# A change to a kernel

A Trainium2 kernel in raw Bass. Each change is traced through the code before it is run; then its result is given, and at the end why.

## The inputs

From the reference program:

~~~python
D_MODEL = 2048
BATCH = 1
SEQ = 256
DEPTH = 2
N_MIXERS = 2
GRID_W = 64
NORM_EPS = 1e-6
MLSTM_HEADS = 4
MLSTM_V_DIM = D_MODEL // MLSTM_HEADS
MLSTM_QK_DIM = MLSTM_V_DIM // 2
MLSTM_CHUNK = 128
MLSTM_F_BIAS_LO = 3.0
MLSTM_F_BIAS_HI = 6.0
MLSTM_IN = 2 * MLSTM_HEADS * MLSTM_QK_DIM + 2 * MLSTM_HEADS * MLSTM_V_DIM + 4 * MLSTM_HEADS
ATTN_HEAD_DIM = 128
ATTN_Q_HEADS = D_MODEL // ATTN_HEAD_DIM
ATTN_KV_HEADS = 4
ATTN_GROUPS = ATTN_Q_HEADS // ATTN_KV_HEADS
ATTN_Q_BLOCK = 128
ROPE_THETA = 10000.0
ATTN_IN = (ATTN_Q_HEADS + 2 * ATTN_KV_HEADS) * ATTN_HEAD_DIM
PEER_HEADS = 8
PEER_N_KEYS = 128
PEER_EXPERTS = PEER_N_KEYS ** 2
PEER_TOPK = 16
PEER_QUERY_DIM = 256
PEER_HALF = PEER_QUERY_DIM // 2
PEER_TOKEN_BLOCK = 128
PEER_V_SCALE = PEER_HEADS ** -0.5
kernel_name = "hybrid_mlstm_axialgqa_peer_encoder"
_drawn_inputs = setup_inputs
def setup_inputs(seed: int = 0) -> dict:
    key = jax.random.key(seed)
    ks = jax.random.split(key, 17)
    n_a = (DEPTH + N_MIXERS - 1) // N_MIXERS
    n_b = DEPTH // N_MIXERS
    f32 = jnp.float32
    nrm = lambda k, shape, scale: jax.random.normal(k, shape, f32) * scale
    gain = lambda k, shape: 1.0 + 0.05 * jax.random.normal(k, shape, f32)
    nq = ATTN_Q_HEADS * ATTN_HEAD_DIM
    f_bias = jnp.linspace(MLSTM_F_BIAS_LO, MLSTM_F_BIAS_HI, MLSTM_HEADS, dtype=f32)
    base = jnp.array([0.0, 1.0, 0.0, 1.0], f32)[:, None] * f_bias[None, :]
    return {
        'x': nrm(ks[0], (BATCH, SEQ, D_MODEL), 1.0),
        'ln_mix': gain(ks[1], (DEPTH, D_MODEL)),
        'ln_ffn': gain(ks[2], (DEPTH, D_MODEL)),
        'mlstm_w_in': nrm(ks[3], (n_a, D_MODEL, MLSTM_IN), D_MODEL ** -0.5),
        'mlstm_gate_bias': base[None] + nrm(ks[4], (n_a, 4, MLSTM_HEADS), 0.1),
        'mlstm_head_norm': gain(ks[5], (n_a, MLSTM_HEADS, MLSTM_V_DIM)),
        'mlstm_w_out': nrm(ks[6], (n_a, MLSTM_HEADS * MLSTM_V_DIM, D_MODEL), (MLSTM_HEADS * MLSTM_V_DIM) ** -0.5),
        'attn_w_in': nrm(ks[7], (n_b, D_MODEL, ATTN_IN), D_MODEL ** -0.5),
        'attn_q_norm': gain(ks[8], (n_b, ATTN_HEAD_DIM)),
        'attn_k_norm': gain(ks[9], (n_b, ATTN_HEAD_DIM)),
        'attn_w_out': nrm(ks[10], (n_b, nq, D_MODEL), nq ** -0.5),
        'peer_wq': nrm(ks[11], (DEPTH, D_MODEL, PEER_HEADS * PEER_QUERY_DIM), D_MODEL ** -0.5),
        'peer_k1': nrm(ks[12], (DEPTH, PEER_N_KEYS, PEER_HALF), PEER_HALF ** -0.5),
        'peer_k2': nrm(ks[13], (DEPTH, PEER_N_KEYS, PEER_HALF), PEER_HALF ** -0.5),
        'peer_u': nrm(ks[14], (DEPTH, PEER_EXPERTS, D_MODEL), D_MODEL ** -0.5),
        'peer_v': nrm(ks[15], (DEPTH, PEER_EXPERTS, D_MODEL), PEER_V_SCALE),
    }
def setup_inputs(seed=0):
    import zlib
    import numpy as np
    out = dict(_drawn_inputs(seed))
    spreads = {}
    factors = {'attn_q_norm': 4.857, 'attn_k_norm': 4.643}
    for name, (base, spread) in spreads.items():
        noise = np.random.default_rng([zlib.crc32(name.encode()), seed]).standard_normal(out[name].shape)
        drawn = base * np.exp(spread * noise) if base else spread * noise
        out[name] = __import__('jax').numpy.asarray(drawn.astype(out[name].dtype))
    for name, factor in factors.items():
        out[name] = (out[name] * factor).astype(out[name].dtype)
    return out
~~~

## The kernel

This version passes the check below. Parts that the changes do not touch are left out, as marked.

~~~python
import concourse.bass as bass
from concourse import mybir
from contextlib import ExitStack
import numpy as np
F32 = mybir.dt.float32
F32R = mybir.dt.float32r
U32 = mybir.dt.uint32
ALU = mybir.AluOpType
ACT = mybir.ActivationFunctionType
AX = mybir.AxisListType
P = 128
GRID_W = 64
EPS = 1e-6
ROPE_THETA = 10000.0
MASKED = -1e30
GELU_C = float(np.sqrt(2.0 / np.pi))
GELU_A = 0.044715
C_ID, C_IOTA, C_POW = 0, 128, 144
C_COS = C_POW + 8
C_SIN = C_COS + 256
C_KEPT = C_SIN + 128
M_TRI, M_ONES, M_MASK = 0, 256, 384
M_SEL = M_MASK + 4 * 256
M_ALL = M_SEL + 8 * 128
C_TRI, C_ONES, C_MASK, C_SEL = (C_KEPT + m for m in (M_TRI, M_ONES, M_MASK, M_SEL))
C_ALL = C_KEPT + M_ALL
# ... lines 27 to 54 left out
    def __init__(self, eng, sem):
        self.eng, self.sem, self.n, self.loop = eng, sem, 0, 0
    def did(self, ins):
        self.n += 1
        ins.then_inc(self.sem, 1)
        return self.loop + self.n
    def need(self, count):
        self.eng.wait_ge(self.sem, count)
def trunk_kernel(nc, consts, x, ln_mix, ln_ffn, m_w_in, m_gate_bias, m_head_norm, m_w_out,
                 a_w_in, a_q_norm, a_k_norm, a_w_out, wq, k1T, k2T, u_tab, v_tab, out):
    D = x.shape[-1]
    KT = D // P
    NB = x.shape[1] // P
    T = NB * P
    M_HEADS, M_V = m_head_norm.shape[1:]
    M_QK = M_V // 2
    NQK, NV = M_HEADS * M_QK, M_HEADS * M_V
    DH = a_q_norm.shape[-1]
    A_HEADS = a_w_out.shape[1] // DH
    A_KV = (a_w_in.shape[2] // DH - A_HEADS) // 2
    HEADS = wq.shape[2] // (2 * P)
    TOPK = 16
    CH = 512
    QK = KT // 4
    SLOT = QK * CH
    NU, NVS = 4, 8
    UNITS = NB * HEADS
    assert SLOT == D and NB == 2 and T == 256 and M_V == CH and DH == P
    with ExitStack() as ctx:
        def sb(name, cols, dt=F32, rows=P):
            return ctx.enter_context(nc.sbuf_tensor(name, [rows, cols], dt))
        placed = {}
        def sb_placed(name, cols):
            placed[name] = -(-nc.sbuf_base // 32) * 32
            return sb(name, cols)
        def parts_in(name, cols, host, at=0):
            return nc.alloc_sbuf_tensor_at(name, [P, cols], F32R, offset=placed[host] + 4 * at)
        def sem(name):
            return ctx.enter_context(nc.semaphore(name))
# ... lines 94 to 105 left out
        ident = const[:, C_ID:C_ID + P]
# ... lines 107 to 110 left out
        actT = actT_sb[:, :].rearrange("p (k t) -> p k t", t=T)
# ... lines 112 to 122 left out
        EXPERTS = u_tab.shape[1]
        u_rows, v_rows = (t.rearrange("l e d -> (l e) d") for t in (u_tab, v_tab))
        banks = [ctx.enter_context(nc.psum_tensor(f"bank{i}", [P, CH], F32)) for i in range(8)]
        acc, trb, mis = banks[0:4], banks[4:6], banks[6:8]
# ... lines 127 to 144 left out
        s_full, s_used, p_ready = sem("s_full"), sem("s_used"), sem("p_ready")
        h_full, h_out, msh_ready, rh_ready, h_ready = (sem(n) for n in ("h_full", "h_out", "msh_ready", "rh_ready", "h_ready"))
        sq_ready, msq_ready, rq_ready, qk_ready = (sem(n) for n in ("sq_ready", "msq_ready", "rq_ready", "qk_ready"))
        as_full, amax_ready, ap_ready, an_ready, o_full, o_hi, o_out = (sem(n) for n in ("as_full", "amax_ready", "ap_ready", "an_ready", "o_full", "o_hi", "o_out"))
        wq_landed = [sem("wq_landed0"), sem("wq_landed1")]
        wq0_landed = [sem("wq0_landed0"), sem("wq0_landed1")]
        rq_full, rq_out, rt_full, rt_out, sc_full, sc_out = (sem(n) for n in ("rq_full", "rq_out", "rt_full", "rt_out", "sc_full", "sc_out"))
        top_ready, gexp_ready, idx_ready, idx_taken = (sem(n) for n in ("top_ready", "gexp_ready", "idx_ready", "idx_taken"))
        u_landed = [sem(f"u_landed{s}") for s in range(NU)]
        v_landed = [sem(f"v_landed{s}") for s in range(NVS)]
        u_used = sem("u_used")
        v_used = sem("v_used")
        tanh_in, tanh_out, w_ready, diag_ready = sem("tanh_in"), sem("tanh_out"), sem("w_ready"), sem("diag_ready")
# ... lines 158 to 163 left out
        def m_D(u):
            return mproj[:, u // 8, (u % 8) * T:(u % 8 + 1) * T]
# ... lines 166 to 185 left out
        taken = [0]
        def tile(cols, dt=F32):
            taken[0] += cols
            assert taken[0] <= 3072
            t = shared[:, taken[0] - cols:taken[0]]
            return t.bitcast(dt) if dt is not F32 else t
        q_nat, q_T, onehot = tile(2 * 2 * P), tile(2 * 2 * P), tile(512)
        scur, srep, cand, crep = tile(2 * P), tile(2 * P), tile(256), tile(256)
        t_val, t_idx, t_idf = tile(32), tile(32, U32), tile(32)
        c_top, c_pos, c_ab, sel_if = tile(16), tile(16, U32), tile(32, U32), tile(32)
        negmax, g_exp, g_sum, g_rec, gate_next, gate_cur = tile(1), tile(16), tile(1), tile(1), tile(16), tile(16)
        idx_next = sb("idx_next", 16, U32)
        idx_cur = [sb("idx_cur0", 16, U32), sb("idx_cur1", 16, U32)]
        dots, e_x2, e_t, e_in, e_th, e_p, e_w = (tile(16) for i in range(7))
        diag = [sb(f"diag{i}", P) for i in range(4)]
        u_slot, v_slot = ring[0:NU], ring[NU:NU + NVS]
        FIRST_QUERY_SLOT = 4
        wq0_slot = [v_slot[FIRST_QUERY_SLOT + i].rearrange("p (k n) -> p k n", n=2 * P) for i in range(2)]
        GR = {}
# ... lines 205 to 209 left out
        def group_filled(pe, g):
            return tr_full[g % 2]
        def wait_bank(pe, g):
            if g >= 2:
                pe.wait_ge(tr_out[g % 2], g // 2)
        def wait_groups(eng, first, n):
            for par in range(2):
                last = max((g for g in range(first, first + n) if g % 2 == par), default=None)
                if last is not None:
                    eng.wait_ge(tr_out[par], last // 2 + 1)
        def copy_group(eng, copy, g, dst, cols=512, rows=P):
            eng.wait_ge(tr_full[g % 2], g // 2 + 1)
            src = trb[g % 2][0:rows, 0:cols]
            if len(dst.shape) == 3:
                src = src.rearrange("p (k t) -> p k t", t=dst.shape[2])
            copy(dst, src).then_inc(tr_out[g % 2], 1)
        def norm_dst(g, of=None):
            b, q = g // 4, g % 4
            return (actT if of is None else of)[:, 4 * q:4 * q + 4, b * P:(b + 1) * P]
        SPLIT = {name: 8 * i for i, name in enumerate(("n0", "h", "n2"))}
        def hi_groups(act, copy, name, groups):
            for g in groups:
                at = GR[name] + g
                act.wait_ge(tr_full[at % 2], at // 2 + 1)
                copy(norm_dst(g, actT_hi), trb[at % 2][:, :].rearrange("p (k t) -> p k t", t=P)).then_inc(tr_hi, 1)
        def lo_groups(dve, name, groups):
            for g in groups:
                at = GR[name] + g
                dve.wait_ge(tr_hi, SPLIT[name] + g + 1)
                nc.vector.tensor_tensor(norm_dst(g, actT_lo), trb[at % 2][:, :].rearrange("p (k t) -> p k t", t=P),
                                        norm_dst(g, actT_hi).bitcast(F32), ALU.subtract).then_inc(tr_out[at % 2], 1)
        def hi_weights(act, c, quarters):
            for j in quarters:
                act.wait_ge(w_landed[j], c * 16 + 16)
                nc.scalar.copy(w_hi_of[j], ring[j]).then_inc(w_hi, 1)
        def lo_weights(eng, ops, c, quarters):
            for j in quarters:
                eng.wait_ge(w_hi, c * 4 + (j + 1))
                ops.tensor_tensor(w_lo_of[j], ring[j], w_hi_of[j].bitcast(F32), ALU.subtract).then_inc(w_lo[j], 1)
        def qkT_dst(g):
            return m_qkT[:, 2 * g:2 * g + 2, :]
        GROUPS = [(k, k + 4) for k in range(0, TOPK, 4)]
        LAST_GROUPS = GROUPS[:2] + [(k, k + 1) for k in range(8, TOPK)]
        EXTRA = len(LAST_GROUPS) - len(GROUPS)
        W_CH = {"m_in": (0, 12), "m_out": (12, 4), "a_in": (16, 6), "a_out": (22, 4)}
        M_CHUNKS = 16
        ALL_CHUNKS = 26
        waits_passed = {"pool": sem("pool_waits_passed"), "dve": sem("dve_waits_passed")}
        def settle(eng):
            eng.sem_inc(waits_passed["pool" if eng is pool_engine[0] else "dve"], 1)
        pool_engine = [None]
        block = ctx.enter_context(nc.Block())
        @block.sync
        def _(sp):
            sp.dma_start(xb[0], x[0, 0:P, :]).then_inc(x_in[0], 16)
            sp.dma_start(const[:, :], consts[:, 0:C_KEPT]).then_inc(consts_in, 16)
            sp.dma_start(gain[:, :], ln_mix[0].partition_broadcast(P)).then_inc(gain_in, 16)
            sp.dma_start(xb[1], x[0, P:2 * P, :]).then_inc(x_in[1], 16)
            sp.dma_start(w_gate[:, :].rearrange("p (k n) -> p k n", n=16),
                         m_w_in[0, :, 2 * NQK + 2 * NV:].rearrange("(k p) n -> p k n", p=P)).then_inc(wg_in, 16)
            sp.dma_start(bias[:, :], m_gate_bias[0].rearrange("t h -> (t h)").partition_broadcast(P)).then_inc(wg_in, 16)
            def load_chunks(w, first, n):
                with sp.Fori(0, n) as c:
                    for j in range(4):
                        sp.wait_ge(w_used, c * 4 + (4 * first + j + 1))
                        src = w[j * CH:(j + 1) * CH, bass.ds(c * CH, CH)]
                        sp.dma_start(ring[j].rearrange("p (k n) -> p k n", n=CH),
                                     src.rearrange("(k p) n -> p k n", p=P)).then_inc(w_landed[j], 16)
            def load_queries(l):
                keys = [k1T, k2T]
                for i in range(2):
                    if l:
                        sp.wait_ge(sc_out, HEADS + 1)
                    sp.dma_start(keysT[:, i * P:(i + 1) * P], keys[i][l]).then_inc(keys_in, 16)
                half = D // 2
                def load(h, slots=wq_slot, landed=wq_landed):
                    for i in range(2):
                        sp.dma_start(slots[i], wq[l, i * half:(i + 1) * half, bass.ds(h * (2 * P), 2 * P)]
                                     .rearrange("(k p) n -> p k n", p=P)).then_inc(landed[i], 16)
                load(0, wq0_slot, wq0_landed)
                load(1)
                with sp.Fori(2, HEADS) as h:
                    sp.wait_ge(rq_full, h + (l * (HEADS + 1) + 1))
                    load(h)
            load_chunks(m_w_in[0], *W_CH["m_in"])
            load_chunks(m_w_out[0], *W_CH["m_out"])
            sp.wait_ge(h_ready, 8)
            load_queries(0)
            for i, g in enumerate((a_q_norm, a_k_norm)):
                sp.dma_start(qkgain[:, i * P:(i + 1) * P], g[0].partition_broadcast(P)).then_inc(qkg_in, 16)
            sp.wait_ge(u_used, NU + UNITS * TOPK)
            load_chunks(a_w_in[0], *W_CH["a_in"])
            load_chunks(a_w_out[0], *W_CH["a_out"])
            sp.wait_ge(o_full, A_HEADS)
            load_queries(1)
            sp.wait_ge(x_out, 4 * (NB + 1))
            sp.dma_start(out[0, 0:P, :], xb[0]).then_inc(stored, 16)
            for n in range(4):
                sp.wait_ge(x_out, 4 * (NB + 1) + n + 1)
                sp.dma_start(out[0, P:2 * P, n * CH:(n + 1) * CH], xb[1][:, n * CH:(n + 1) * CH]).then_inc(stored, 16)
            sp.wait_ge(stored, 16 * 5)
        @block.gpsimd
        def _(pool):
# ... lines 313 to 315 left out
            def rsqrt_of(out_, in_, n):
                return nc.gpsimd.tensor_tensor(out_, in_, minus_half[:, 0:n], ALU.pow)
            def norm(s, blocks=range(NB)):
                for b in blocks:
                    pool.wait_ge(ms_ready, 2 * s + b + 1)
                    rsqrt_of(rstd[:, b:b + 1], ms[:, b:b + 1], 1).then_inc(rstd_ready, 1)
            def gathers(l):
                pool.wait_ge(w_used, 4 + 4 * (M_CHUNKS if l == 0 else ALL_CHUNKS))
                if l:
                    pool.wait_ge(acc_out, 4 + 2 * ALL_CHUNKS)
                def unit(gu, par, first=False):
                    pool.wait_ge(idx_ready, gu + 1)
                    settle(pool)
                    nc.gpsimd.tensor_copy(idx_cur[par][:, :], idx_next[:, :]).then_inc(idx_taken, 1)
                    pool.wait_ge(idx_taken, gu + 1)
                    for k in range(TOPK):
                        pool.wait_ge(u_used, gu * TOPK + (k + 1))
                        settle(pool)
                        nc.gpsimd.indirect_dma_start(
                            out=u_slot[k % NU], out_offset=None, in_=u_rows,
                            in_offset=bass.IndirectOffsetOnAxis(ap=idx_cur[par][:, k:k + 1], axis=0),
                        ).then_inc(u_landed[k % NU], 16)
                        if first and k == FIRST_QUERY_SLOT:
                            pool.wait_ge(rq_full, l * (HEADS + 1) + 2)
                        pool.wait_ge(v_used, gu * TOPK + (k + 1))
                        settle(pool)
                        nc.gpsimd.indirect_dma_start(
                            out=v_slot[k % NVS], out_offset=None, in_=v_rows,
                            in_offset=bass.IndirectOffsetOnAxis(ap=idx_cur[par][:, k:k + 1], axis=0),
                        ).then_inc(v_landed[k % NVS], 16)
                        if first and k == 0:
                            norm(2 * l + 1, [1])
# ... lines 348 to 352 left out
            def lo_chunks(first, end):
                with pool.Fori(first, end) as c:
                    lo_weights(pool, nc.gpsimd, c, range(4))
# ... lines 356 to 376 left out
        def _(act):
# ... lines 378 to 381 left out
            def load_gain(i):
                act.dma_start(gain[:, :], gains[i].partition_broadcast(P)).then_inc(gain_in, 16)
            def square(s, b):
                if s == 0:
                    act.wait_ge(x_in[b], 16)
                elif s % 2 == 1:
                    act.wait_ge(acc_out, 4 + 2 * (M_CHUNKS if s == 1 else ALL_CHUNKS) - 1 + b)
                else:
                    act.wait_ge(x_out, 4 * (NB * (s // 2 - 1) + b + 1))
                nc.scalar.activation(xn[b], xb[b], ACT.Square, accum_out=ssq[:, b:b + 1]).then_inc(ssq_ready, 1)
            def copy_groups(name, b, dst):
                for g in range(4 * b, 4 * b + 4):
                    if (GR[name] + g) % 2 == 0:
                        copy_group(act, copy, GR[name] + g, dst(g))
            def split_ahead(c, quarters=3):
                hi_weights(act, c, [3])
                hi_weights(act, c + 1, range(quarters))
            def project_chunk(dst, pair, par, func=ACT.Copy):
                c = pair * 2 + par
                split_ahead(c)
                for b in range(NB):
                    if b == 0:
                        act.wait_ge(first_full, c + 1)
                    else:
                        act.wait_ge(w_used, c * 4 + 8)
                    nc.scalar.activation(dst[:, b, bass.ds(pair * (2 * CH) + par * CH, CH)],
                                         acc[2 * par + b][:, :], func).then_inc(acc_out, 1)
            def project(dst, c0, c1, func=ACT.Copy):
                with act.Fori(c0 // 2, c1 // 2) as pair:
                    for par in range(2):
                        project_chunk(dst, pair, par, func)
# ... lines 413 to 441 left out
            for i in range(8):
                act.wait_ge(h_full, i + 1)
                b, head = i // 4, i % 4
                nc.scalar.copy(m_h[:, b, head * M_V:(head + 1) * M_V], acc[i % 4][:, :]).then_inc(h_out, 1)
                if i:
                    st.need(st.n)
# ... lines 448 to 450 left out
            hi_groups(act, copy, "h", range(8))
            hi_weights(act, 13, range(3))
            with act.Fori(13, 15) as c:
                split_ahead(c)
            hi_weights(act, 15, [3])
            def peer(l):
                def router(h, blocks=slice(0, NB)):
                    n = h + (l * (HEADS + 1) + 1) if blocks != slice(0, 1) else l * (HEADS + 1)
                    lo, hi = blocks.start, blocks.stop
                    act.wait_ge(rq_full, n + 1)
                    nc.scalar.copy(q_nat[:, lo * 2 * P:hi * 2 * P], mis[0][:, lo * 2 * P:hi * 2 * P]).then_inc(rq_out, 1)
                    act.wait_ge(rt_full, n + 1)
                    q_t = [t.rearrange("p (s t) -> p s t", s=2)[:, :, lo * P:hi * P] for t in (q_T[:, :], trb[0][:, :])]
                    nc.scalar.copy(*q_t).then_inc(rt_out, 1)
                    act.wait_ge(sc_full, n + 1)
                    nc.scalar.copy(scores_bh[:, blocks, bass.ds(h * (2 * P), 2 * P)],
                                   mis[1][:, lo * 2 * P:hi * 2 * P].rearrange("p (b n) -> p b n", b=hi - lo)).then_inc(sc_out, 1)
                def gate_exp(gu):
                    act.wait_ge(top_ready, gu + 1)
                    nc.scalar.activation(g_exp[:, :], c_top[:, :], ACT.Exp, bias=negmax[:, :],
                                         accum_out=g_sum[:, :]).then_inc(gexp_ready, 1)
                def unit(gu, more, groups=GROUPS, head=None):
                    for j, (k0, k1) in enumerate(groups):
                        if j == 1 and head is not None:
                            router(head)
                        act.wait_ge(tanh_in, gu * 4 + (EXTRA * l + j + 1))
                        nc.scalar.activation(e_th[:, k0:k1], e_in[:, k0:k1], ACT.Tanh, scale=GELU_C).then_inc(tanh_out, 1)
                        act.wait_ge(w_ready, gu * 4 + (EXTRA * l + j + 5))
                        for k in range(k0, k1):
                            act.wait_ge(v_used, gu * TOPK + (k - 4 + NVS + 1))
                            nc.scalar.activation(diag[k % 4][:, :], ident, ACT.Copy,
                                                 scale=e_w[:, k:k + 1]).then_inc(diag_ready, 1)
                        if j == 1 and more:
                            gate_exp(gu + 1)
                def results(b):
                    act.wait_ge(v_used, NVS + (l * UNITS + (b + 1) * HEADS) * TOPK)
                    for n in range(4):
                        nc.scalar.copy(xb[b][:, n * CH:(n + 1) * CH], acc[n][:, :]).then_inc(x_out, 1)
                base = l * UNITS
                name = f"n{2 * l + 1}"
                square(2 * l + 1, 0)
                copy_groups(name, 0, norm_dst)
                router(0, slice(0, 1))
                gate_exp(base)
                square(2 * l + 1, 1)
                copy_groups(name, 1, norm_dst)
                router(0, slice(1, 2))
                if l == 0:
                    act.wait_ge(xn_ready, 4)
                    load_gain(3)
                with act.Fori(0, HEADS - 1) as h:
                    unit(h + base, True, head=h + 1)
                unit(base + HEADS - 1, True)
                results(0)
                if l == 0:
                    square(2, 0)
                with act.Fori(0, HEADS - 1) as h:
                    unit(h + (base + HEADS), True)
                unit(base + UNITS - 1, False, LAST_GROUPS)
                results(1)
# ... lines 511 to 569 left out
        def _(pe):
# ... lines 571 to 574 left out
            def norm(s, name, b):
                pe.wait_ge(xn_ready, 2 * s + b + 1)
                transposes(name, xn[b], b)
            def transposed_group(name, src, g):
                at, q = GR[name] + g, g % 4
                wait_bank(pe, at)
                for i in range(4):
                    f = 4 * q + i
                    last = tp(trb[at % 2][:, i * P:(i + 1) * P], src[:, f * P:(f + 1) * P], ident)
                last.then_inc(tr_full[at % 2], 1)
            def transposes(name, src, b, ready=None):
                for g in range(4 * b, 4 * b + 4):
                    if ready is not None:
                        pe.wait_ge(ready, g + 1)
                    transposed_group(name, src, g)
                wait_groups(pe, GR[name] + 4 * b, 4)
            def project(first, end, second=None, within=None):
                def quarter(c, par, b, j):
                    if j == 0:
                        pe.wait_ge(acc_out, c * 2 + (b + 1))
                    if b == 0:
                        pe.wait_ge(w_lo[j], c + 1)
                    for k in range(QK):
                        x_hi, x_lo = (t[:, QK * j + k, b * P:(b + 1) * P] for t in (actT_hi, actT_lo))
                        w_hi_k, w_lo_k = (t[j][:, k * CH:(k + 1) * CH] for t in (w_hi_of, w_lo_of))
                        for i, (xp, wp) in enumerate(((x_hi, w_hi_k), (x_hi, w_lo_k), (x_lo, w_hi_k))):
                            last = mm(acc[2 * par + b][:, :], xp, wp, start=(j == 0 and k == 0 and i == 0),
                                      stop=(j == 3 and k == QK - 1 and i == 2), skip_group_check=True)
                    if b == 1:
                        last.then_inc(w_used, 1)
                    elif j == 3:
                        last.then_inc(first_full, 1)
                def by_quarters(c, par):
                    for j in range(4):
                        for b in range(NB):
                            quarter(c, par, b, j)
                def by_blocks(c):
                    for b, j in ((0, 0), (0, 1), (0, 2), (1, 0), (0, 3), (1, 1), (1, 2), (1, 3)):
                        if (b, j) == (1, 3):
                            within()
                        quarter(c, c % 2, b, j)
                if second is not None:
                    for b, j in ((0, 0), (0, 1), (1, 0), (1, 1), (0, 2), (1, 2), (0, 3), (1, 3)):
                        if (b, j) == (1, 0):
                            second()
                        quarter(first, 0, b, j)
                    by_quarters(first + 1, 1)
                    first += 2
                stop = end - 2 if within is not None else end
                if first < stop:
                    with pe.Fori(first // 2, stop // 2) as pair:
                        for par in range(2):
                            by_quarters(pair * 2 + par, par)
                if within is not None:
                    by_quarters(end - 2, 0)
                    by_blocks(end - 1)
            def router(l, h, blocks=(0, 1)):
                n = h + (l * (HEADS + 1) + 1) if blocks != (0,) else l * (HEADS + 1)
                first = isinstance(h, int) and h == 0
                slots = wq0_slot if first else wq_slot
                for i in range(2):
                    if first:
                        pe.wait_ge(wq0_landed[i], 16 * (l + 1))
                    else:
                        pe.wait_ge(wq_landed[i], h * 16 + l * (HEADS - 1) * 16)
                for b in blocks:
                    for k in range(KT):
                        last = mm(mis[0][:, b * 2 * P:(b + 1) * 2 * P], actT[:, k, b * P:(b + 1) * P],
                                  slots[k // 8][:, k % 8, :], start=(k == 0), stop=(k == KT - 1),
                                  skip_group_check=True)
                last.then_inc(rq_full, 1)
                pe.wait_ge(rq_out, n + 1)
                for side in range(2):
                    for b in blocks:
                        i = 2 * side + b
                        last = tp(trb[0][:, i * P:(i + 1) * P],
                                  q_nat[:, (2 * b + side) * P:(2 * b + side + 1) * P], ident)
                last.then_inc(rt_full, 1)
                pe.wait_ge(rt_out, n + 1)
                for b in blocks:
                    for side in range(2):
                        i = 2 * b + side
                        last = mm(mis[1][:, i * P:(i + 1) * P], q_T[:, (2 * side + b) * P:(2 * side + b + 1) * P],
                                  keysT[:, side * P:(side + 1) * P], start=True, stop=True, skip_group_check=True)
                last.then_inc(sc_full, 1)
            def next_first(l):
                pe.wait_ge(keys_in, 32 * (l + 1))
                norm(2 * l + 1, f"n{2 * l + 1}", 0)
                router(l, 0, (0,))
            for b in range(NB):
                norm(0, "n0", b)
            project(0, 2)
            pe.wait_ge(wg_lo, 1)
            for k in range(KT):
                parts = ((w_gate_hi, actT_hi), (w_gate_lo, actT_hi), (w_gate_hi, actT_lo))
                for i, (wp, xp) in enumerate(parts):
                    last = mm(mis[0][0:16, 0:T], wp[:, k * 16:(k + 1) * 16], xp[:, k, :],
                              start=(k == 0 and i == 0), stop=(k == KT - 1 and i == 2))
            last.then_inc(gT_full, 1)
            pe.wait_ge(gT_ready, 1)
# ... lines 675 to 702 left out
            for i in range(8):
                if i >= 2:
                    pe.wait_ge(bc_used, 2 * (i - 1))
                mm(mis[i % 2][:, 0:T], shared[0:8, M_SEL + i * P:M_SEL + (i + 1) * P], aT[:, :],
                   start=True, stop=True).then_inc(bc_full, 1)
            project(6, 8)
            wait_groups(pe, GR["qk"], 8)
# ... lines 710 to 742 left out
            def peer(l):
                def seed(b):
                    for n in range(4):
                        mm(acc[n][:, :], ident, xb[b][:, n * CH:(n + 1) * CH], start=True, stop=False,
                           skip_group_check=True)
                def unit(gu, end, head=None):
                    for k in range(TOPK):
                        if k == 4 and head is not None:
                            router(l, head)
                        pe.wait_ge(diag_ready, gu * TOPK + (k + 1))
                        pe.wait_ge(v_landed[k % NVS], gu * 32 + (16 * (k // NVS) + 16))
                        for n in range(4):
                            last = mm(acc[n][:, :], diag[k % 4][:, :], v_slot[k % NVS][:, n * CH:(n + 1) * CH],
                                      start=False, stop=end and k == TOPK - 1, skip_group_check=True)
                        last.then_inc(v_used, 1)
                base = l * UNITS
                norm(2 * l + 1, f"n{2 * l + 1}", 1)
                router(l, 0, (1,))
                seed(0)
                with pe.Fori(0, HEADS - 1) as h:
                    unit(h + base, False, head=h + 1)
                unit(base + HEADS - 1, True)
                pe.wait_ge(x_out, 4 * (NB * l + 1))
                seed(1)
                with pe.Fori(0, HEADS - 1) as h:
                    unit(h + (base + HEADS), False)
                unit(base + UNITS - 1, True)
            peer(0)
            norm(2, "n2", 0)
# ... lines 772 to 789 left out
            def a_scores(h):
                if h >= 2:
                    pe.wait_ge(ap_ready, 2 * (h - 1))
                for b in range(NB):
                    last = mm(mis[h % 2][:, b * T:(b + 1) * T], actT[:, h, b * P:(b + 1) * P],
                              a_kT[:, h // (A_HEADS // A_KV), :], start=True, stop=True, skip_group_check=True)
                last.then_inc(as_full, 1)
# ... lines 797 to 823 left out
        def _(dve):
# ... lines 825 to 830 left out
            def norm(s, b, gain_no):
                dve.wait_ge(ssq_ready, 2 * s + b + 1)
                v.tensor_scalar(ms[:, b:b + 1], ssq[:, b:b + 1], 1.0 / D, EPS, ALU.mult, ALU.add).then_inc(ms_ready, 1)
                dve.wait_ge(rstd_ready, 2 * s + b + 1)
                dve.wait_ge(gain_in, 16 * (gain_no + 1))
                v.scalar_tensor_tensor(out=xn[b], in0=xb[b], scalar=rstd[:, b:b + 1], in1=gain[:, :],
                                       op0=ALU.mult, op1=ALU.mult).then_inc(xn_ready, 1)
            def copy_groups(name, groups, dst):
                for g in groups:
                    if (GR[name] + g) % 2:
                        copy_group(dve, copy, GR[name] + g, dst(g))
            def topk(l, gu, su, heads_seen):
                dve.wait_ge(sc_out, heads_seen)
                n = did(v.tensor_copy(scur[:, :], scores[:, bass.ds(su * (2 * P), 2 * P)]))
                need(n)
                S = [scur[:, i * P:(i + 1) * P] for i in range(2)]
                R = [srep[:, i * P:(i + 1) * P] for i in range(2)]
# ... lines 848 to 882 left out
                v.max(c_top[:, 8:16], crep[:, :]).then_inc(top_ready, 1)
                dve.wait_ge(top_ready, gu + 1)
                settle(dve)
                need(did(v.max_index(c_pos[:, 8:16], c_top[:, 8:16], crep[:, :])))
# ... lines 887 to 895 left out
                if not isinstance(gu, int) or gu > 0:
                    dve.wait_ge(idx_taken, gu)
                v.scalar_tensor_tensor(out=idx_next[:, :], in0=sel_if[:, 0:16], scalar=float(P),
                                       in1=sel_if[:, 16:32], op0=ALU.mult, op1=ALU.add).then_inc(idx_ready, 1)
                dve.wait_ge(gexp_ready, gu + 1)
                need(did(v.reciprocal(g_rec[:, :], g_sum[:, :])))
                did(v.tensor_scalar(gate_next[:, :], g_exp[:, :], g_rec[:, :], None, ALU.mult))
# ... lines 903 to 925 left out
            dve.wait_ge(gT_full, 1)
            copy(gatesT[:, :], mis[0][0:16, 0:T]).then_inc(gT_ready, 1)
            dve.wait_ge(gates_full, 1)
            n = did(v.tensor_tensor(g_sb[:, :].rearrange("p (b g) -> p b g", b=NB),
# ... lines 930 to 934 left out
            def w4(t):
                return t[:, 0:16].rearrange("p (x h) -> p x h", h=4)
# ... lines 937 to 952 left out
            did(v.tensor_copy(gB[:, :], mis[1][:, 0:16]))
            v.tensor_tensor(w4(ga), g_i, w4(mis[1]), ALU.subtract).then_inc(a_ready, 1)
            for g in range(8):
                if (GR["qk"] + g) % 2:
# ... lines 957 to 998 left out
            def head_ms(b):
                dve.wait_ge(act_done, 4 * b + 4)
                c = slice(4 * b, 4 * b + 4)
                v.tensor_scalar(h_ms[:, c], h_ssq[:, c], 1.0 / M_V, EPS, ALU.mult, ALU.add).then_inc(msh_ready, 1)
# ... lines 1003 to 1017 left out
            def peer(l):
                def unit(b, gu, nxt, groups=GROUPS):
                    start = st.loop + st.n
                    need(start)
                    dve.wait_ge(w_ready, gu * 4 + (EXTRA * l + 4))
                    did(v.tensor_copy(gate_cur[:, :], gate_next[:, :]))
                    def dot(k):
                        dve.wait_ge(u_landed[k % NU], gu * 64 + (16 * (k // NU) + 16))
                        v.tensor_tensor_reduce(u_slot[k % NU], u_slot[k % NU], xn[b], 1.0, 0.0, ALU.mult, ALU.add,
                                               dots[:, k:k + 1]).then_inc(u_used, 1)
                    def pre(k0, k1):
                        c = slice(k0, k1)
                        dve.wait_ge(u_used, gu * TOPK + (NU + k1))
                        need(did(v.tensor_tensor(e_x2[:, c], dots[:, c], dots[:, c], ALU.mult)))
                        need(did(v.tensor_scalar(e_t[:, c], e_x2[:, c], GELU_A, 1.0, ALU.mult, ALU.add)))
                        v.tensor_tensor(e_in[:, c], e_t[:, c], dots[:, c], ALU.mult).then_inc(tanh_in, 1)
                    def post(j):
                        c = slice(*groups[j])
                        dve.wait_ge(tanh_out, gu * 4 + (EXTRA * l + j + 1))
                        need(did(v.scalar_tensor_tensor(out=e_p[:, c], in0=e_th[:, c], scalar=1.0, in1=dots[:, c],
                                                        op0=ALU.add, op1=ALU.mult)))
                        v.scalar_tensor_tensor(out=e_w[:, c], in0=e_p[:, c], scalar=0.5, in1=gate_cur[:, c],
                                               op0=ALU.mult, op1=ALU.mult).then_inc(w_ready, 1)
                    begun = {k0: j for j, (k0, k1) in enumerate(groups)}
                    ended = {k1: j for j, (k0, k1) in enumerate(groups)}
                    for k in range(TOPK):
                        dot(k)
                        single = groups[begun.get(k, 0)] == (k, k + 1)
                        if not single and k in begun and k:
                            post(begun[k] - 1)
                        if k + 1 in ended:
                            j = ended[k + 1]
                            pre(*groups[j])
                            if single:
                                if groups[j - 1][1] - groups[j - 1][0] > 1:
                                    post(j - 1)
                                post(j)
                        if k == 8 and nxt:
                            topk(l, *nxt)
                    if not single:
                        post(len(groups) - 1)
                base = l * UNITS
                seen = l * (HEADS + 1) + 1
                UNIT_STEPS = 39
                with dve.Fori(0, HEADS - 1) as h:
                    at = st.n
                    st.loop = h * UNIT_STEPS
                    unit(0, h + base, (h + (base + 1), h + 1, h + (seen + 2)))
                    assert st.n - at == UNIT_STEPS, st.n - at
                st.loop = 0
                st.n = at + UNIT_STEPS * (HEADS - 1)
                unit(0, base + HEADS - 1, (base + HEADS, HEADS, seen + HEADS))
                with dve.Fori(0, HEADS - 1) as h:
                    at = st.n
                    st.loop = h * UNIT_STEPS
                    unit(1, h + (base + HEADS), (h + (base + HEADS + 1), h + (HEADS + 1), seen + HEADS))
                    assert st.n - at == UNIT_STEPS, st.n - at
                st.loop = 0
                st.n = at + UNIT_STEPS * (HEADS - 1)
                unit(1, base + UNITS - 1, None, LAST_GROUPS)
# ... lines 1078 to 1087 left out
            HC = CH // DH
# ... lines 1089 to 1123 left out
            def maxima(h):
                c = slice(2 * (h % 2), 2 * (h % 2) + 2)
                dve.wait_ge(as_full, h + 1)
                need(did(v.tensor_reduce(a_mx[:, c], mis[h % 2][:, :].rearrange("p (b s) -> p b s", b=NB),
                                         AX.X, ALU.max)))
                v.tensor_scalar(a_nmx[:, c], a_mx[:, c], -1.0, None, ALU.mult).then_inc(amax_ready, 1)
            def output_lo(h):
                dve.wait_ge(o_hi, h + 1)
                v.tensor_tensor(actT_lo[:, h, :], acc[h % 4][:, 0:T], actT_hi[:, h, :].bitcast(F32),
                                ALU.subtract).then_inc(o_out, 1)
# ... lines 1134 to 1153 left out
_INS = ["x", "ln_mix", "ln_ffn", "mlstm_w_in", "mlstm_gate_bias", "mlstm_head_norm", "mlstm_w_out", "attn_w_in",
        "attn_q_norm", "attn_k_norm", "attn_w_out", "peer_wq", "peer_k1", "peer_k2", "peer_u", "peer_v"]
def kernel(**inputs):
# ... lines 1157 to 1162 left out
    for name in ["consts"] + _INS:
        if name == "consts":
            a = constants()
        else:
            a = _np.asarray(inputs[name])
            if name in ("peer_k1", "peer_k2"):
                a = a.transpose(0, 2, 1)
            a = _np.ascontiguousarray(a)
        arrays[f"in_{name}_dram"] = a
        args.append(nc.dram_tensor(f"in_{name}_dram", a.shape, _mybir.dt.from_np(a.dtype), kind="ExternalInput").ap())
    shape = _np.asarray(inputs["x"]).shape
    args.append(nc.dram_tensor("out_dram", shape, _mybir.dt.float32, kind="ExternalOutput").ap())
    trunk_kernel(nc, *args)
    r = _run(nc, [arrays], core_ids=[0])
    return r.results[0]["out_dram"]
~~~

## The check

Each version is built for the chip and then run in the instruction-level simulator with its race detector on. The run must end, and the outputs must be finite and agree with the reference within bounds. A version can fail by a data race, a semaphore race, a deadlock, NaN or inf, wrong values, a read of memory that it has not written, or a refusal by the build. The simulator fills memory that was never written with NaN and refuses most reads of bytes that still belong to an earlier tile.

## Change 1, to the kernel above

~~~diff
--- before.py
+++ after.py
@@ -72,7 +72,7 @@
     DH = a_q_norm.shape[-1]
     A_HEADS = a_w_out.shape[1] // DH
     A_KV = (a_w_in.shape[2] // DH - A_HEADS) // 2
-    HEADS = wq.shape[2] // (2 * P)
+    HEADS = wq.shape[1]
     TOPK = 16
     CH = 512
     QK = KT // 4
@@ -148,7 +148,7 @@
         as_full, amax_ready, ap_ready, an_ready, o_full, o_hi, o_out = (sem(n) for n in ("as_full", "amax_ready", "ap_ready", "an_ready", "o_full", "o_hi", "o_out"))
         wq_landed = [sem("wq_landed0"), sem("wq_landed1")]
         wq0_landed = [sem("wq0_landed0"), sem("wq0_landed1")]
-        rq_full, rq_out, rt_full, rt_out, sc_full, sc_out = (sem(n) for n in ("rq_full", "rq_out", "rt_full", "rt_out", "sc_full", "sc_out"))
+        rq_full, rq_out, sc_full, sc_out = (sem(n) for n in ("rq_full", "rq_out", "sc_full", "sc_out"))
         top_ready, gexp_ready, idx_ready, idx_taken = (sem(n) for n in ("top_ready", "gexp_ready", "idx_ready", "idx_taken"))
         u_landed = [sem(f"u_landed{s}") for s in range(NU)]
         v_landed = [sem(f"v_landed{s}") for s in range(NVS)]
@@ -189,7 +189,7 @@
             assert taken[0] <= 3072
             t = shared[:, taken[0] - cols:taken[0]]
             return t.bitcast(dt) if dt is not F32 else t
-        q_nat, q_T, onehot = tile(2 * 2 * P), tile(2 * 2 * P), tile(512)
+        q_T, onehot = tile(2 * 2 * P), tile(512)
         scur, srep, cand, crep = tile(2 * P), tile(2 * P), tile(256), tile(256)
         t_val, t_idx, t_idf = tile(32), tile(32, U32), tile(32)
         c_top, c_pos, c_ab, sel_if = tile(16), tile(16, U32), tile(32, U32), tile(32)
@@ -281,11 +281,11 @@
                     if l:
                         sp.wait_ge(sc_out, HEADS + 1)
                     sp.dma_start(keysT[:, i * P:(i + 1) * P], keys[i][l]).then_inc(keys_in, 16)
-                half = D // 2
+                rows = wq.rearrange("l h p n -> (l h p) n")
                 def load(h, slots=wq_slot, landed=wq_landed):
                     for i in range(2):
-                        sp.dma_start(slots[i], wq[l, i * half:(i + 1) * half, bass.ds(h * (2 * P), 2 * P)]
-                                     .rearrange("(k p) n -> p k n", p=P)).then_inc(landed[i], 16)
+                        sp.dma_start(slots[i].rearrange("p k n -> p (k n)"),
+                                     rows[bass.ds(h * P + l * HEADS * P, P), i * SLOT:(i + 1) * SLOT]).then_inc(landed[i], 16)
                 load(0, wq0_slot, wq0_landed)
                 load(1)
                 with sp.Fori(2, HEADS) as h:
@@ -454,14 +454,15 @@
                 split_ahead(c)
             hi_weights(act, 15, [3])
             def peer(l):
-                def router(h, blocks=slice(0, NB)):
+                def router_query(h, blocks=slice(0, NB)):
                     n = h + (l * (HEADS + 1) + 1) if blocks != slice(0, 1) else l * (HEADS + 1)
                     lo, hi = blocks.start, blocks.stop
                     act.wait_ge(rq_full, n + 1)
-                    nc.scalar.copy(q_nat[:, lo * 2 * P:hi * 2 * P], mis[0][:, lo * 2 * P:hi * 2 * P]).then_inc(rq_out, 1)
-                    act.wait_ge(rt_full, n + 1)
-                    q_t = [t.rearrange("p (s t) -> p s t", s=2)[:, :, lo * P:hi * P] for t in (q_T[:, :], trb[0][:, :])]
-                    nc.scalar.copy(*q_t).then_inc(rt_out, 1)
+                    q_t = [t.rearrange("p (s t) -> p s t", s=2)[:, :, lo * P:hi * P] for t in (q_T[:, :], mis[0][:, :])]
+                    nc.scalar.copy(*q_t).then_inc(rq_out, 1)
+                def router_scores(h, blocks=slice(0, NB)):
+                    n = h + (l * (HEADS + 1) + 1) if blocks != slice(0, 1) else l * (HEADS + 1)
+                    lo, hi = blocks.start, blocks.stop
                     act.wait_ge(sc_full, n + 1)
                     nc.scalar.copy(scores_bh[:, blocks, bass.ds(h * (2 * P), 2 * P)],
                                    mis[1][:, lo * 2 * P:hi * 2 * P].rearrange("p (b n) -> p b n", b=hi - lo)).then_inc(sc_out, 1)
@@ -471,8 +472,8 @@
                                          accum_out=g_sum[:, :]).then_inc(gexp_ready, 1)
                 def unit(gu, more, groups=GROUPS, head=None):
                     for j, (k0, k1) in enumerate(groups):
-                        if j == 1 and head is not None:
-                            router(head)
+                        if j == 2 and head is not None:
+                            router_scores(head)
                         act.wait_ge(tanh_in, gu * 4 + (EXTRA * l + j + 1))
                         nc.scalar.activation(e_th[:, k0:k1], e_in[:, k0:k1], ACT.Tanh, scale=GELU_C).then_inc(tanh_out, 1)
                         act.wait_ge(w_ready, gu * 4 + (EXTRA * l + j + 5))
@@ -480,7 +481,9 @@
                             act.wait_ge(v_used, gu * TOPK + (k - 4 + NVS + 1))
                             nc.scalar.activation(diag[k % 4][:, :], ident, ACT.Copy,
                                                  scale=e_w[:, k:k + 1]).then_inc(diag_ready, 1)
-                        if j == 1 and more:
+                        if j == 1 and head is not None:
+                            router_query(head)
+                        if j == 2 and more:
                             gate_exp(gu + 1)
                 def results(b):
                     act.wait_ge(v_used, NVS + (l * UNITS + (b + 1) * HEADS) * TOPK)
@@ -490,11 +493,13 @@
                 name = f"n{2 * l + 1}"
                 square(2 * l + 1, 0)
                 copy_groups(name, 0, norm_dst)
-                router(0, slice(0, 1))
+                router_query(0, slice(0, 1))
+                router_scores(0, slice(0, 1))
                 gate_exp(base)
                 square(2 * l + 1, 1)
                 copy_groups(name, 1, norm_dst)
-                router(0, slice(1, 2))
+                router_query(0, slice(1, 2))
+                router_scores(0, slice(1, 2))
                 if l == 0:
                     act.wait_ge(xn_ready, 4)
                     load_gain(3)
@@ -629,7 +634,6 @@
                     by_quarters(end - 2, 0)
                     by_blocks(end - 1)
             def router(l, h, blocks=(0, 1)):
-                n = h + (l * (HEADS + 1) + 1) if blocks != (0,) else l * (HEADS + 1)
                 first = isinstance(h, int) and h == 0
                 slots = wq0_slot if first else wq_slot
                 for i in range(2):
@@ -637,20 +641,15 @@
                         pe.wait_ge(wq0_landed[i], 16 * (l + 1))
                     else:
                         pe.wait_ge(wq_landed[i], h * 16 + l * (HEADS - 1) * 16)
-                for b in blocks:
+                t0, t1 = blocks[0] * P, (blocks[-1] + 1) * P
+                for side in range(2):
                     for k in range(KT):
-                        last = mm(mis[0][:, b * 2 * P:(b + 1) * 2 * P], actT[:, k, b * P:(b + 1) * P],
-                                  slots[k // 8][:, k % 8, :], start=(k == 0), stop=(k == KT - 1),
-                                  skip_group_check=True)
+                        last = mm(mis[0][:, side * T + t0:side * T + t1], slots[k // 8][:, k % 8, side * P:(side + 1) * P],
+                                  actT[:, k, t0:t1], start=(k == 0), stop=(k == KT - 1), skip_group_check=True)
                 last.then_inc(rq_full, 1)
+            def router_scores(l, h, blocks=(0, 1)):
+                n = h + (l * (HEADS + 1) + 1) if blocks != (0,) else l * (HEADS + 1)
                 pe.wait_ge(rq_out, n + 1)
-                for side in range(2):
-                    for b in blocks:
-                        i = 2 * side + b
-                        last = tp(trb[0][:, i * P:(i + 1) * P],
-                                  q_nat[:, (2 * b + side) * P:(2 * b + side + 1) * P], ident)
-                last.then_inc(rt_full, 1)
-                pe.wait_ge(rt_out, n + 1)
                 for b in blocks:
                     for side in range(2):
                         i = 2 * b + side
@@ -661,6 +660,7 @@
                 pe.wait_ge(keys_in, 32 * (l + 1))
                 norm(2 * l + 1, f"n{2 * l + 1}", 0)
                 router(l, 0, (0,))
+                router_scores(l, 0, (0,))
             for b in range(NB):
                 norm(0, "n0", b)
             project(0, 2)
@@ -749,6 +749,8 @@
                     for k in range(TOPK):
                         if k == 4 and head is not None:
                             router(l, head)
+                        if k == 5 and head is not None:
+                            router_scores(l, head)
                         pe.wait_ge(diag_ready, gu * TOPK + (k + 1))
                         pe.wait_ge(v_landed[k % NVS], gu * 32 + (16 * (k // NVS) + 16))
                         for n in range(4):
@@ -759,6 +761,7 @@
                 norm(2 * l + 1, f"n{2 * l + 1}", 1)
                 router(l, 0, (1,))
                 seed(0)
+                router_scores(l, 0, (1,))
                 with pe.Fori(0, HEADS - 1) as h:
                     unit(h + base, False, head=h + 1)
                 unit(base + HEADS - 1, True)
@@ -1167,6 +1170,9 @@
             a = _np.asarray(inputs[name])
             if name in ("peer_k1", "peer_k2"):
                 a = a.transpose(0, 2, 1)
+            if name == "peer_wq":
+                layers, d, n = a.shape
+                a = a.reshape(layers, d // P, P, n // (2 * P), 2 * P).transpose(0, 3, 2, 1, 4).reshape(layers, n // (2 * P), P, -1)
             a = _np.ascontiguousarray(a)
         arrays[f"in_{name}_dram"] = a
         args.append(nc.dram_tensor(f"in_{name}_dram", a.shape, _mybir.dt.from_np(a.dtype), kind="ExternalInput").ap())
~~~

### Trace

1. The diff, hunk by hunk.
- `HEADS = wq.shape[1]`: head count from a new host layout.
- Semaphores `rt_full`, `rt_out` removed.
- Tile `q_nat` removed; later tiles in `shared` move down 512 columns.
- SP `load`: source is `rows[bass.ds(h * P + l * HEADS * P, P), i * SLOT:(i + 1) * SLOT]`.
- ACT `router` becomes `router_query` (`mis[0]` to `q_T`, `rq_out`) and `router_scores` (`mis[1]` to scores, `sc_out`).
- ACT `unit`: `router_scores` at the start of j=2, `router_query` at the end of j=1, `gate_exp(gu + 1)` from the end of j=1 to the end of j=2.
- ACT prologue: both halves called for each block.
- PE `router`: weights stationary, `actT` moving, into `mis[0]`; transposes through `trb[0]` gone.
- PE `router_scores`: waits `rq_out`, writes `mis[1]`; called in `next_first`, at k=5 and after `seed(0)`.
- Host: `peer_wq` reshaped.

2. Does the host layout match the load? `peer_wq` is (2, 2048, 2048). It reshapes to (2, 16, 128, 8, 256), is transposed to (layer, head, p, k, n), and ends as (2, 8, 128, 4096). `wq.shape[1]` is 8. For h=0, l=0 the rows are 0..127; for h=7, l=1 they start at 7·128 + 1024 = 1920 and end at 2047, the last row. Columns `i * SLOT` with SLOT=2048 hold k = 8i..8i+7, each 256 wide. The slot view "p k n" is flattened in the same order, and PE reads `slots[k // 8][:, k % 8, ...]`. The layouts match.

3. Is the direct product right? A matmul gives stationary.T @ moving, so `slots[..][:, k % 8, side * P:(side + 1) * P]` against `actT[:, k, t0:t1]` gives [query dim, tokens]. Side 1 starts at column T=256. `q_T` is read at `(2 * side + b) * P`, which is side·256 + b·128, the same place. The output is at most 256 fp32 columns. Side 1's `start` clears the bank's written bits, but side 0's group is complete by then and the Trainium skill's PSUM page says that the data stay. Values are sound. The stationary operand is 128 columns, legal. `mm` is defined in lines left out.

4. Can `mis[0]`, `mis[1]` or `q_T` collide? PE rewrites `mis[0]` for the next head only after the preceding `router_scores` passed `pe.wait_ge(rq_out, n + 1)`, so ACT's read has finished. ACT rewrites `q_T` only after the previous `act.wait_ge(sc_full, n + 1)`, which the last score matmul raises. PE rewrites `mis[1]` after `rq_out` n+1, raised by an ACT copy that stands behind the previous score copy in ACT's strict FIFO. All three close.

5. Does `seed(0)`, now before `router_scores(l, 0, (1,))`, lose a wait? It writes `acc` and reads `xb[0]`. Ahead of it on PE, `norm(2 * l + 1, ..., 1)` waits for `xn_ready`. That follows `square(2 * l + 1, 1)`, which for l=0 waits `acc_out` ≥ 4 + 32 - 1 + 1 = 36, the last count of the projection. The removed waits were not what held it.

6. Does the split router itself block in the first unit, gu=0, head=1? PE consumes k=0..3, runs `router` at k=4 and raises `rq_full`. It then needs `diag_ready` 5. ACT gives diags 4..7 with `v_used` ≥ gu·16 + k + 5, that is 9..12. The printed `results` wait starts that count at NVS=8, so these need elements 0..3 consumed, which PE has done. ACT then runs `router_query(1)` and PE at k=5 gets `rq_out`. PE raises `sc_full`, and ACT's `router_scores` at the start of j=2 raises `sc_out`. No cycle so far.

7. Who now waits on the moved `gate_exp`? DVE, inside `topk`: `dve.wait_ge(gexp_ready, gu + 1)`. In `unit` the call is `if k == 8 and nxt: topk(l, *nxt)`. Trace DVE for gu=0 with GROUPS (0,4), (4,8), (8,12), (12,16):
- dots 0..3, `pre(0, 4)`: `tanh_in` = 1.
- dot 4, `post(0)`; dots 5..7, `pre(4, 8)`: `tanh_in` = 2.
- dot 8, `post(1)`, then `topk` with gu=1. It waits `sc_out`, raises `top_ready`, raises `idx_ready`, then waits `gexp_ready` ≥ 2.
- `pre(8, 12)`, which would make `tanh_in` 3, stands at k=11, behind that call.

8. What does ACT need before `gate_exp(1)`? At j=2 it does `router_scores(1)`, then `act.wait_ge(tanh_in, gu * 4 + (EXTRA * l + j + 1))`, which is 3. Only at the end of the j=2 pass does `if j == 2 and more: gate_exp(gu + 1)` run. `gexp_ready` stands at 1, from the prologue's `gate_exp(base)`. So ACT needs `tanh_in` 3 from DVE's `pre(8, 12)`, while DVE needs `gexp_ready` 2 from ACT's `gate_exp(1)`. This is a cycle.

9. Could an offset on either semaphore dissolve it? `tanh_in` is compared with j+1, exactly the number of `pre` calls up to group j. A start above 0 would let the passing kernel's Tanh read `e_in` before it was written. Likewise a start above 0 on `gexp_ready` would let the `reciprocal` read `g_sum` early. `w_ready` has a base of 4, but these two waits show none. Parts of `topk` are left out, yet its `gexp_ready` wait and its place before k=11 are printed. In the old order `gate_exp` followed j=1, needing only `tanh_in` 2, so there was no cycle.

10. Can another engine release them? PE has diags 0..7, consumes k=0..7 and stops at `diag_ready` 9, which ACT's j=2 would give. Pool has `u_used` 4 + 9 = 13, issues the u and v gathers through k=12, and stops at `u_used` 14. Neither raises `tanh_in` or `gexp_ready`. SP's loads only follow `rq_full`. Nothing frees the pair.

11. The remaining place is the loads. SP reloads `wq_slot` after `rq_full`, still raised by the last matmul that reads the slots, and the gather at slot 4 still waits `rq_full` l·9 + 2. No race found there. The SBUF need falls.

12. The printed lines show sound layouts, sums and bank ordering, and no illegal operand. The fault met first, on every schedule, is the cycle in the first expert unit of layer 0: ACT at `tanh_in` ≥ 3 and DVE at `gexp_ready` ≥ 2. The forecast is that the run stops there as a deadlock.

Verdict before the run: it deadlocks (chance of passing: 3 in 100).

### Result

The version deadlocked.

~~~text
DeadlockException: Deadlock detected!
simulate(): machine quiescent with 7 timeline(s) still parked — deadlock:
  Core 0: ACT waits for DVE, DVE waits for ACT.
  The program has branches, so an instruction said to be still to come may never run.
  Core 0: ACT is stuck at I-2391 (Activation, kernel.py:478): tanh_in (Sem191) is 2 and must be >= 3. DVE I-7915 (TensorTensor, kernel.py:1036) adds 1 on each pass of its loop, and DVE is stuck in that loop at I-8060; 43 more instructions would add to it.
  Core 0: DVE is stuck at I-8060 (Reciprocal, kernel.py:904): gexp_ready (Sem174) is 1 and must be >= 2. ACT I-2414 (Activation, kernel.py:471) would add 1, but comes 11 instructions after I-2391, where ACT is stuck; 6 more instructions would add to it.
  Core 0: PE is stuck at I-5336 (RegisterAlu, just before kernel.py:757): diag_ready (Sem194) is 8 and must be >= 9. ACT I-2336 (Activation, kernel.py:482) adds 1 on each pass of its loop, and ACT is stuck in that loop at I-2391; 127 more instructions would add to it.
  Core 0: SP is stuck at I-9883 (FusedRegOps, just before kernel.py:287): rq_full (Sem169) is 3 and must be >= 4. PE I-5292 (Matmult, kernel.py:647) adds 1 on each pass of its loop, and PE is stuck in that loop at I-5336; 3 more instructions would add to it.
  Core 0: PL is stuck at I-504 (EventSemaphore, just before kernel.py:334): u_used (Sem189) is 13 and must be >= 14. DVE I-10001 (ISA, kernel.py:1029) adds 1 on each pass of its loop, and DVE is stuck in that loop at I-8060; 127 more instructions would add to it.
~~~

## Why change 1 failed

Another version passed the same check. Against the failing version:

~~~diff
--- before.py
+++ after.py
@@ -474,6 +474,8 @@
                     for j, (k0, k1) in enumerate(groups):
                         if j == 2 and head is not None:
                             router_scores(head)
+                        if j == 2 and more:
+                            gate_exp(gu + 1)
                         act.wait_ge(tanh_in, gu * 4 + (EXTRA * l + j + 1))
                         nc.scalar.activation(e_th[:, k0:k1], e_in[:, k0:k1], ACT.Tanh, scale=GELU_C).then_inc(tanh_out, 1)
                         act.wait_ge(w_ready, gu * 4 + (EXTRA * l + j + 5))
@@ -483,8 +485,6 @@
                                                  scale=e_w[:, k:k + 1]).then_inc(diag_ready, 1)
                         if j == 1 and head is not None:
                             router_query(head)
-                        if j == 2 and more:
-                            gate_exp(gu + 1)
                 def results(b):
                     act.wait_ge(v_used, NVS + (l * UNITS + (b + 1) * HEADS) * TOPK)
                     for n in range(4):
~~~

The cycle is between ACT and DVE in the first expert unit, gu=0. In the printed DVE `unit`, `if k == 8 and nxt:` runs `topk` for unit 1 before `pre(8, 12)`, which stands at k=11. `topk` waits `dve.wait_ge(gexp_ready, gu + 1)` with gu=1, so 2, before its `reciprocal` (I-8060). The count is 1, from the prologue's `gate_exp(base)`.

The change moved `gate_exp(gu + 1)` from the end of ACT's group j=1 to the end of j=2. ACT first meets `act.wait_ge(tanh_in, gu * 4 + (EXTRA * l + j + 1))`, which is 3, at I-2391. Only `pre(0, 4)` and `pre(4, 8)` have run, so `tanh_in` is 2. The third comes from `pre(8, 12)`, behind the stuck `reciprocal`. PE, SP and Pool only wait downstream.

The repair puts `if j == 2 and more: gate_exp(gu + 1)` ahead of that wait and behind `router_scores(head)`, which supplies the `sc_out` that `topk` needs before `top_ready`. This removes the cycle itself.

The rule is that an in-order stream cannot pass an unmet wait. The code gives both waits, the message names both, and the Trainium skill calls the ScalarE and VectorE queues strict FIFO. By that rule a chip would hang too; not run.

The trace in hindsight. The forecast was right. Steps 7 and 8 decided it: DVE holds `pre(8, 12)` behind `topk`, and ACT holds `gate_exp(1)` behind `tanh_in` 3. The message confirms `tanh_in` 2 against 3 and `gexp_ready` 1 against 2. Step 10's `diag_ready` 9 and `u_used` 13 against 14 recount correctly. SP's stop at `rq_full` 3 against 4 was not worked out. Step 11's "The SBUF need falls" is false: `q_nat` is a slice of `shared`, and the diff changes no SBUF allocation, so only 512 columns inside `shared` come free. Step 3 leans on the left-out `mm`, and step 7 on the partly left-out `topk`, whose deciding wait is printed. The passing version keeps the new layout, direct product and split router, which settles those doubts for the simulator only.

To carry over. When a signalling instruction is moved past a wait on one engine, find the consumer of its semaphore and check whether the increment that the crossed wait needs is issued after that consumer's own wait.
